# Half-tile signalling of the modulated activations (DVE to PE to ACT/DVE to PE), and the place of the gated transpose in the SwiGLU loop

A Trainium2 kernel in raw Bass, reviewed for correctness before it was run.

## The reference

~~~python
import jax, jax.numpy as jnp
from jax import lax
import numpy as np
D_MODEL = 1024
BATCH = 1
SEQ = 256
DEPTH = 2
CHUNK = 64
HEAD_DIM = 64
SB_HEADS = 4
SB_WIDTH = SB_HEADS * HEAD_DIM
SB_BLOCK = 128
POOL_WINDOWS = (2, 4, 8, 16)
N_POOL_GROUPS = len(POOL_WINDOWS)
POOL_GROUP = 64
POOL_WIDTH = N_POOL_GROUPS * POOL_GROUP
SW_Q_HEADS = 8
SW_KV_HEADS = 2
SW_GROUP = SW_Q_HEADS // SW_KV_HEADS
SW_WINDOW = 128
SW_WINDOW_CHUNKS = SW_WINDOW // CHUNK
SW_Q_WIDTH = SW_Q_HEADS * HEAD_DIM
SW_KV_WIDTH = SW_KV_HEADS * HEAD_DIM
ROPE_THETA = 10000.0
IN_SPLITS = (SB_WIDTH, SB_WIDTH, SB_WIDTH, POOL_WIDTH, SW_Q_WIDTH, SW_KV_WIDTH, SW_KV_WIDTH)
IN_COLS = sum(IN_SPLITS)
SPLIT_POINTS = tuple(int(v) for v in np.cumsum(IN_SPLITS)[:-1])
N_BRANCH = 3
D_FF = 2816
N_EXPERTS = 8
TOP_K = 2
D_FF_EXPERT = 3584
MOE_BLOCK = 256
N_DENSE = (DEPTH + 1) // 2
N_MOE = DEPTH // 2
LN_EPS = 1e-5
DEEPNORM_ALPHA = (2 * DEPTH) ** 0.25
DEEPNORM_BETA = (8 * DEPTH) ** -0.25
kernel_name = 'hybrid_streaming_sb_pool_swa_moe_trunk'
def normalize(x):
    xf = x.astype(jnp.float32)
    mu = jnp.mean(xf, axis=-1, keepdims=True)
    var = jnp.mean(jnp.square(xf - mu), axis=-1, keepdims=True)
    return ((xf - mu) * lax.rsqrt(var + LN_EPS)).astype(x.dtype)
def layer_norm(x, g, b):
    return normalize(x) * g + b
def ada_modulation(c, w, b):
    m = jax.nn.silu(c) @ w + b
    shift, scale, gate = jnp.split(m, 3, axis=-1)
    return shift[:, None], scale[:, None], gate[:, None]
def rotary(t, pos):
    half = HEAD_DIM // 2
    inv_freq = jnp.power(ROPE_THETA, -jnp.arange(half, dtype=jnp.float32) / half)
    ang = pos.astype(jnp.float32)[:, None] * inv_freq[None, :]
    cos = jnp.cos(ang)[None, :, None, :]
    sin = jnp.sin(ang)[None, :, None, :]
    tf = t.astype(jnp.float32)
    t1, t2 = tf[..., :half], tf[..., half:]
    return jnp.concatenate([t1 * cos - t2 * sin, t2 * cos + t1 * sin], axis=-1).astype(t.dtype)
def stick_breaking_attention(q, k, v):
    b, s, h, d = q.shape
    n_blk = s // SB_BLOCK
    kf = k.astype(jnp.float32)
    vf = v.astype(jnp.float32)
    q_blocks = q.astype(jnp.float32).reshape(b, n_blk, SB_BLOCK, h, d).transpose(1, 0, 2, 3, 4)
    key_pos = jnp.arange(s)
    def one_block(args):
        q_blk, blk = args
        query_pos = blk * SB_BLOCK + jnp.arange(SB_BLOCK)
        past = key_pos[None, :] < query_pos[:, None]
        z = jnp.einsum('bqhd,bkhd->bhqk', q_blk, kf) * (HEAD_DIM ** -0.5)
        log_keep = jnp.where(past, jax.nn.log_sigmoid(-z), 0.0)
        log_rest = lax.cumsum(log_keep, axis=3, reverse=True) - log_keep
        log_w = jnp.where(past, z + log_keep + log_rest, -jnp.inf)
        return jnp.einsum('bhqk,bkhd->bqhd', jnp.exp(log_w), vf)
    out = lax.map(one_block, (q_blocks, jnp.arange(n_blk)))
    return out.transpose(1, 0, 2, 3, 4).reshape(b, s, h * d).astype(q.dtype)
def multiscale_pool(u, w_pool, pool_scale):
    b, s, _ = u.shape
    uf = u.astype(jnp.float32)
    count_pos = jnp.arange(s, dtype=jnp.float32)[None, :, None] + 1.0
    groups = []
    for g, win in enumerate(POOL_WINDOWS):
        ug = uf[..., g * POOL_GROUP:(g + 1) * POOL_GROUP]
        csum = jnp.cumsum(ug, axis=1)
        lagged = jnp.pad(csum, ((0, 0), (win, 0), (0, 0)))[:, :s]
        groups.append((csum - lagged) / jnp.minimum(count_pos, win) - ug)
    pooled = jnp.stack(groups, axis=2)
    mixed = jnp.einsum('bsgc,gce->bsge', pooled, w_pool)
    return (mixed.reshape(b, s, POOL_WIDTH) * pool_scale).astype(u.dtype)
def sliding_window_sink_attention(q, k, v, sinks):
    b, s = q.shape[:2]
    n_chunk = s // CHUNK
    back = SW_WINDOW_CHUNKS - 1
    qc = q.astype(jnp.float32).reshape(b, n_chunk, CHUNK, SW_KV_HEADS, SW_GROUP, HEAD_DIM)
    def band(t):
        tc = t.astype(jnp.float32).reshape(b, n_chunk, CHUNK, SW_KV_HEADS, HEAD_DIM)
        tp = jnp.pad(tc, ((0, 0), (back, 0), (0, 0), (0, 0), (0, 0)))
        return jnp.concatenate([tp[:, j:j + n_chunk] for j in range(back + 1)], axis=2)
    kb, vb = band(k), band(v)
    slot_chunk = jnp.arange(n_chunk)[:, None] - back + jnp.repeat(jnp.arange(back + 1), CHUNK)[None, :]
    valid = slot_chunk >= 0
    scores = jnp.einsum('bnqhgd,bnkhd->bnhgqk', qc, kb) * (HEAD_DIM ** -0.5)
    scores = jnp.where(valid[None, :, None, None, None, :], scores, -jnp.inf)
    sink = jnp.broadcast_to(sinks.astype(jnp.float32).reshape(SW_KV_HEADS, SW_GROUP)[None, None, :, :, None, None],
                            scores.shape[:-1] + (1,))
    probs = jax.nn.softmax(jnp.concatenate([scores, sink], axis=-1), axis=-1)[..., :-1]
    out = jnp.einsum('bnhgqk,bnkhd->bnqhgd', probs, vb)
    return out.reshape(b, s, SW_Q_WIDTH).astype(q.dtype)
def token_mixer(h, pos, w_in, w_pool, pool_scale, sinks, w_gate, w_branch_a, w_branch_b, w_branch_c, w_out):
    b, s, _ = h.shape
    qa, ka, va, u, qc, kc, vc = jnp.split(h @ w_in, SPLIT_POINTS, axis=-1)
    def heads(t, n):
        return t.reshape(b, s, n, HEAD_DIM)
    y_a = stick_breaking_attention(heads(qa, SB_HEADS), heads(ka, SB_HEADS), heads(va, SB_HEADS))
    y_b = multiscale_pool(u, w_pool, pool_scale)
    y_c = sliding_window_sink_attention(rotary(heads(qc, SW_Q_HEADS), pos), rotary(heads(kc, SW_KV_HEADS), pos),
                                        heads(vc, SW_KV_HEADS), sinks)
    g_a, g_b, g_c = jnp.split(jax.nn.sigmoid(h @ w_gate), N_BRANCH, axis=-1)
    merged = g_a * (y_a @ w_branch_a) + g_b * (y_b @ w_branch_b) + g_c * (y_c @ w_branch_c)
    return merged @ w_out
def swiglu(h, w1, w3, w2):
    return (jax.nn.silu(h @ w1) * (h @ w3)) @ w2
def moe_swiglu(h, w_router, b_router, w1, w3, w2):
    b, s, d = h.shape
    n_tok = b * s
    xf = h.reshape(n_tok, d)
    logits = (xf @ w_router).astype(jnp.float32) + b_router.astype(jnp.float32)
    top_logit, top_idx = lax.top_k(logits, TOP_K)
    top_w = jax.nn.softmax(top_logit, axis=-1)
    e_flat = top_idx.reshape(-1)
    w_flat = top_w.reshape(-1)
    tok_flat = jnp.repeat(jnp.arange(n_tok, dtype=jnp.int32), TOP_K)
    order = jnp.argsort(e_flat)
    e_sorted, tok_sorted, w_sorted = e_flat[order], tok_flat[order], w_flat[order]
    counts = jnp.bincount(e_flat, length=N_EXPERTS)
    padded = (counts + MOE_BLOCK - 1) // MOE_BLOCK * MOE_BLOCK
    start = jnp.cumsum(counts) - counts
    padded_end = jnp.cumsum(padded)
    padded_start = padded_end - padded
    dest = padded_start[e_sorted] + jnp.arange(n_tok * TOP_K) - start[e_sorted]
    n_rows = n_tok * TOP_K + N_EXPERTS * MOE_BLOCK
    n_blk = n_rows // MOE_BLOCK
    row_tok = jnp.zeros((n_rows,), jnp.int32).at[dest].set(tok_sorted)
    row_w = jnp.zeros((n_rows,), jnp.float32).at[dest].set(w_sorted)
    blk_exp = jnp.clip(jnp.searchsorted(padded_end, jnp.arange(n_blk) * MOE_BLOCK, side='right'), 0, N_EXPERTS - 1)
    def expert_block(args):
        toks, e = args
        xb = xf[toks]
        return (jax.nn.silu(xb @ w1[e]) * (xb @ w3[e])) @ w2[e]
    out = lax.map(expert_block, (row_tok.reshape(n_blk, MOE_BLOCK), blk_exp))
    y = jnp.zeros((n_tok, d), jnp.float32).at[row_tok].add(out.reshape(n_rows, d).astype(jnp.float32) * row_w[:, None])
    return y.reshape(b, s, d).astype(h.dtype)
def setup_inputs(seed: int = 0) -> dict:
    key = jax.random.key(seed)
    keys = iter(jax.random.split(key, 32))
    def normal(shape, std):
        return jax.random.normal(next(keys), shape, jnp.float32) * std
    L, D = DEPTH, D_MODEL
    beta = DEEPNORM_BETA
    in_gains = (1.0, 1.0, beta, beta, 1.0, 1.0, beta)
    col_gain = jnp.concatenate([jnp.full((w,), g, jnp.float32) for w, g in zip(IN_SPLITS, in_gains)])
    return {
        'x': normal((BATCH, SEQ, D), 1.0),
        'c': normal((BATCH, D), 1.0),
        'w_mod_mix': normal((L, D, 3 * D), 0.2 * D ** -0.5),
        'b_mod_mix': normal((L, 3 * D), 0.02),
        'w_in': normal((L, D, IN_COLS), D ** -0.5) * col_gain,
        'w_pool': normal((L, N_POOL_GROUPS, POOL_GROUP, POOL_GROUP), POOL_GROUP ** -0.5),
        'pool_scale': 1.0 + normal((L, POOL_WIDTH), 0.1),
        'sinks': normal((L, SW_Q_HEADS), 0.5),
        'w_gate': normal((L, D, N_BRANCH * D), D ** -0.5),
        'w_branch_a': normal((L, SB_WIDTH, D), beta * SB_WIDTH ** -0.5),
        'w_branch_b': normal((L, POOL_WIDTH, D), beta * POOL_WIDTH ** -0.5),
        'w_branch_c': normal((L, SW_Q_WIDTH, D), beta * SW_Q_WIDTH ** -0.5),
        'w_out': normal((L, D, D), beta * D ** -0.5),
        'ln_mix_g': 1.0 + normal((L, D), 0.02),
        'ln_mix_b': normal((L, D), 0.02),
        'w_mod_ffn': normal((L, D, 3 * D), 0.2 * D ** -0.5),
        'b_mod_ffn': normal((L, 3 * D), 0.02),
        'ffn_w1': normal((N_DENSE, D, D_FF), beta * D ** -0.5),
        'ffn_w3': normal((N_DENSE, D, D_FF), beta * D ** -0.5),
        'ffn_w2': normal((N_DENSE, D_FF, D), beta * D_FF ** -0.5),
        'w_router': normal((N_MOE, D, N_EXPERTS), D ** -0.5),
        'b_router': normal((N_MOE, N_EXPERTS), 0.01),
        'exp_w1': normal((N_MOE, N_EXPERTS, D, D_FF_EXPERT), beta * D ** -0.5),
        'exp_w3': normal((N_MOE, N_EXPERTS, D, D_FF_EXPERT), beta * D ** -0.5),
        'exp_w2': normal((N_MOE, N_EXPERTS, D_FF_EXPERT, D), beta * D_FF_EXPERT ** -0.5),
        'ln_ffn_g': 1.0 + normal((L, D), 0.02),
        'ln_ffn_b': normal((L, D), 0.02),
    }
def reference(x, c, w_mod_mix, b_mod_mix, w_in, w_pool, pool_scale, sinks, w_gate, w_branch_a, w_branch_b,
              w_branch_c, w_out, ln_mix_g, ln_mix_b, w_mod_ffn, b_mod_ffn, ffn_w1, ffn_w3, ffn_w2, w_router,
              b_router, exp_w1, exp_w3, exp_w2, ln_ffn_g, ln_ffn_b):
    pos = jnp.arange(x.shape[1])
    for layer in range(DEPTH):
        shift, scale, gate = ada_modulation(c, w_mod_mix[layer], b_mod_mix[layer])
        h = normalize(x) * (1.0 + scale) + shift
        mix = token_mixer(h, pos, w_in[layer], w_pool[layer], pool_scale[layer], sinks[layer], w_gate[layer],
                          w_branch_a[layer], w_branch_b[layer], w_branch_c[layer], w_out[layer])
        x = layer_norm(DEEPNORM_ALPHA * x + (1.0 + gate) * mix, ln_mix_g[layer], ln_mix_b[layer])
        shift, scale, gate = ada_modulation(c, w_mod_ffn[layer], b_mod_ffn[layer])
        h = normalize(x) * (1.0 + scale) + shift
        i = layer // 2
        if layer % 2 == 0:
            ff = swiglu(h, ffn_w1[i], ffn_w3[i], ffn_w2[i])
        else:
            ff = moe_swiglu(h, w_router[i], b_router[i], exp_w1[i], exp_w3[i], exp_w2[i])
        x = layer_norm(DEEPNORM_ALPHA * x + (1.0 + gate) * ff, ln_ffn_g[layer], ln_ffn_b[layer])
    return x
_drawn_inputs = setup_inputs
def setup_inputs(seed=0):
    import zlib
    import numpy as np
    out = dict(_drawn_inputs(seed))
    spreads = {}
    factors = {'w_mod_mix': 2.789,
     'b_mod_mix': 8.0,
     'pool_scale': 8.0,
     'sinks': 48.845,
     'w_branch_c': 3.845,
     'w_mod_ffn': 2.898,
     'b_mod_ffn': 8.0,
     'b_router': 181.845}
    for name, (base, spread) in spreads.items():
        noise = np.random.default_rng([zlib.crc32(name.encode()), seed]).standard_normal(out[name].shape)
        drawn = base * np.exp(spread * noise) if base else spread * noise
        out[name] = __import__('jax').numpy.asarray(drawn.astype(out[name].dtype))
    for name, factor in factors.items():
        out[name] = (out[name] * factor).astype(out[name].dtype)
    return out
~~~

## The kernel before

This version passed the check below.

Parts that the change does not touch are left out, as marked.

~~~python
from contextlib import ExitStack
import numpy as np
import concourse.bass as bass
from concourse import mybir
F32 = mybir.dt.float32
F32R = mybir.dt.float32r
I32 = mybir.dt.int32
ALU = mybir.AluOpType
ACT = mybir.ActivationFunctionType
AX_X = mybir.AxisListType.X
P = 128
D = 1024
KD = D // P
SEQ = 256
TT = SEQ // P
DEPTH = 2
HD = 64
HALF = HD // 2
SB_HEADS = 4
WINDOWS = (2, 4, 8, 16)
Q_HEADS, KV_HEADS = 8, 2
CHUNK = 64
D_FF, D_FFE, EXPERTS = 2816, 3584, 8
EPS = 1e-5
ALPHA = (2 * DEPTH) ** 0.25
SCALE = HD ** -0.5
FAR = -1e30
BANK = 512
QA, KA, VA, UB, QC, KC, VC = 0, 256, 512, 768, 1024, 1536, 1792
PROJ = 1920
SPILL = WINDOWS[-1]
BAND_W = 2 * P + SPILL
C_IDENT, C_ONES, C_PAST, C_TRI = 0, P, 2 * P, 3 * P
C_BAND = 4 * P
C_COS = C_BAND + len(WINDOWS) * BAND_W
C_SIN = C_COS + TT * HD
C_SWM = C_SIN + TT * HD
C_IOTA = C_SWM + P
CONSTS = C_IOTA + SEQ
# ... lines 40 to 63 left out
RING, SPLIT = 6, 3
PIECE = 2048
IN_PANELS = 4
GATE_PANELS = 3 * D // BANK
MODS = 12
MOD_SHIFT_SCALE = 8
MOD_BEFORE = (4, 5, 6, 7, 8, 12, 13, 14, 17, 18, 21, 22)
# ... lines 71 to 108 left out
MIX = Stretch(mix_stream())
DENSE_PANELS, _dense = ffn_stream(D_FF, True)
DENSE = Stretch(_dense)
EXPERT_PANELS, _expert = ffn_stream(D_FFE, False)
EXPERT = Stretch(_expert)
assert EXPERT.n % RING == 0
LAYER_PIECES = MIX.n + DENSE.n
LAYER_SPLITS = MIX.n_split + DENSE.n_split
BRANCH_ORDER = [(0, 0), (1, 0), (1, 1), (0, 1), (2, 0), (2, 1)]
HW1, HW3 = 4, 5
ROUTE = 0
HALF_P = P // 2
FOLDS = 2 * len(EXPERT_PANELS)
LOGITS = 64
DVE_MIX_STEPS, DVE_DENSE_STEPS, DVE_ROUTE_STEPS = 39, 22, 32
ACT_MIX_STEPS = 2
# ... lines 125 to 131 left out
def trunk(nc, I, consts, out):
    with ExitStack() as ctx:
        def sb(name, shape, dt=F32, scope=ctx):
            return scope.enter_context(nc.sbuf_tensor(name, shape, dt))
        def sem(name):
            return ctx.enter_context(nc.semaphore(name))
# ... lines 138 to 194 left out
        ps = ctx.enter_context(nc.psum_tensor("ps", [P, 8, BANK], F32))
# ... lines 196 to 354 left out
        def _(act):
            A = nc.scalar.activation
            def round_piece(stretch, i, load_base, split_base):
                j = stretch.split_no[i]
                act.wait_ge(raw_loaded[i % RING], load_base[i % RING] + stretch.loads[i])
                act.wait_ge(split_used, split_base + j + 1)
                nc.scalar.copy(w_hi[:, j % SPLIT, :], w_raw[:, i % RING, :]).then_inc(split_hi, 1)
            def stream(stretch, load_base, split_base, after):
# ... lines 363 to 366 left out
                    after(j - SPLIT)
                    round_piece(stretch, i, load_base, split_base)
                for j in range(stretch.n_split - SPLIT, stretch.n_split):
                    after(j)
            def root(n, t):
                act.wait_ge(var_ready, n)
                A(std[:, t:t + 1], veps[:, t:t + 1], ACT.Sqrt).then_inc(std_ready, 1)
            def one_plus_scale(sub, free):
                act.wait_ge(mod_sent, sub + 1)
                for c in range(2):
                    ins = A(bank(free + 2 + c), bank(free + 2 + c), ACT.Identity, bias=1.0)
                ins.then_inc(scale_ready, 1)
            def one_plus_gate(sub, held):
                act.wait_ge(gate_sent, sub + 1)
                for c in range(2):
                    ins = A(gate1[:, c * BANK:(c + 1) * BANK], bank(held + 2 + c), ACT.Identity, bias=1.0)
                ins.then_inc(gate1_ready, 1)
            def round_h(sub, t, held):
                act.wait_ge(hT_sent, sub * TT + t + 1)
                for c in range(2):
                    A(actT_hi[:, 4 * c:4 * c + 4, t * P:(t + 1) * P],
                      bank(held + 2 * t + c).rearrange("p (k q) -> p k q", k=4), ACT.Copy).then_inc(hT_hi_ready, 1)
            def norms(sub, n, free, held, ahead):
                ahead(0)
                root(n + 1, 0)
                ahead(1)
                root(n + 2, 0)
                one_plus_scale(sub, free)
                root(n + 3, 1)
                ahead(2)
                round_h(sub, 0, held)
                root(n + 4, 1)
                one_plus_gate(sub, held)
                round_h(sub, 1, held)
            act.wait_ge(c_loaded, 16)
            A(c_act[:, :], c_act[:, :], ACT.Silu).then_inc(c_ready, 1)
            for t in range(TT):
                root(t + 1, t)
            one_plus_scale(0, 4)
# ... lines 406 to 411 left out
            with act.Fori(0, DEPTH) as layer:
                sbase = layer * LAYER_SPLITS
                chain = Chain(act, act_mix, layer * ACT_MIX_STEPS)
                def used(j):
                    act.wait_ge(split_used, sbase + j + 1 + SPLIT)
                def exp_scores(t):
                    act.wait_ge(sc_ready, layer * 2 + t + 1)
# ... lines 419 to 508 left out
                norms(layer * 2 + 1, layer * 8 + 2, 0, 4,
                      lambda i: round_piece(DENSE, i, [layer * layer_loads[s] + MOD0.landed[s] + MIX.landed[s] for s in range(RING)],
                                            sbase + MIX.n_split))
                def panel_events(stretch, panels, split_base, panel0, blocks, folds=None):
                    first_b = {stretch.split_no[i]: p[1] for i, p in enumerate(stretch.pieces) if p[0] == "B" and p[2] == 0}
                    last = {(p[0], p[1]): stretch.split_no[i] for i, p in enumerate(stretch.pieces) if p[0] != "mod"}
                    last = {v: k for k, v in last.items()}
                    last_turn = stretch.split_no[stretch.pieces.index(("C", len(panels) - 2, last_turn_after(panels)))]
                    def gT_part(p):
                        act.wait_ge(gT_sent, panel0 + p + 1)
                        w = panels[p]
                        for b in range(blocks):
# ... lines 521 to 523 left out
                    def after(j):
                        kind, p = last.get(j, ("", 0))
                        if kind == "A":
                            act.wait_ge(split_used, split_base + j + 1 + SPLIT)
                            if p:
                                act.wait_ge(gated_ready, panel0 + p)
                            w = panels[p]
                            if folds is not None:
# ... lines 532 to 534 left out
                            if folds is not None:
                                act.wait_ge(fold_added, folds + 2 * p + 1)
                                ins = A(silu[0:HALF_P, 1, 0:w], fold[:, 0, 0:w], ACT.Silu)
                            ins.then_inc(silu_ready, 1)
                        if kind == "B" and folds is not None:
                            act.wait_ge(split_used, split_base + j + 1 + SPLIT)
                            A(fold[:, 1, 0:panels[p]], ps[HALF_P:P, HW3 + 2, 0:panels[p]], ACT.Copy).then_inc(fold_copied, 1)
                        if j in first_b and first_b[j]:
# ... lines 543 to 550 left out
                with act.Else():
# ... lines 552 to 578 left out
                    with act.Fori(0, EXPERTS) as e:
                        count = act.value_load(counts_i[0:1, bass.ds(e, 1)], min_val=0, max_val=SEQ)
                        def expert(blocks, packed=False):
                            after = panel_events(EXPERT, EXPERT_PANELS, e * EXPERT.n_split + moe_splits,
                                                 e * len(EXPERT_PANELS) + len(DENSE_PANELS), blocks, e * FOLDS if packed else None)
# ... lines 584 to 598 left out
                            def tail(last):
                                for n in range(SPLIT):
                                    after(EXPERT.n - SPLIT + n)
                                    if n == SPLIT - 1:
                                        act.wait_ge(split_used, e * EXPERT.n_split + (moe_splits + EXPERT.n_split + SPLIT))
                                        for b in range(blocks):
                                            ins = A(hbuf[:, b, 0:BANK], bank(2 * b), ACT.Copy)
# ... lines 606 to 625 left out
        def _(dve):
# ... lines 627 to 667 left out
            def statistics(chain, src, t):
# ... lines 669 to 672 left out
                chain.step(nc.vector.bn_aggr(mv[:, t, :], stats[:, t, :, :].rearrange("p c s -> p (c s)")))
                TS(veps[:, t:t + 1], mv[:, t, 1:2], EPS, None, ALU.add).then_inc(var_ready, 1)
            def inverse_std(chain, n, t):
                dve.wait_ge(std_ready, n)
                chain.step(nc.vector.reciprocal(rstd[:, t:t + 1], std[:, t:t + 1]))
            def halves(t):
                return [hbuf[:, t, c * BANK:(c + 1) * BANK] for c in range(2)]
            def residual(chain, f, t):
                for c, part in enumerate(halves(t)):
                    ins = TTn(part, f(t, c), gate1[:, c * BANK:(c + 1) * BANK], ALU.mult)
                chain.step(ins)
                for c, part in enumerate(halves(t)):
                    ins = STT(part, x[:, t, c * BANK:(c + 1) * BANK], ALPHA, part, ALU.mult, ALU.add)
                chain.step(ins)
            def layer_norm(chain, t):
                chain.step(STT(hbuf[:, t, :], hbuf[:, t, :], mv[:, t, 0:1], lnrow[:, 0, :], ALU.subtract, ALU.mult))
                return STT(x[:, t, :], hbuf[:, t, :], rstd[:, t:t + 1], lnrow[:, 1, :], ALU.mult, ALU.add)
            def modulate(chain, t, free):
                for c, part in enumerate(halves(t)):
                    ins = STT(part, x[:, t, c * BANK:(c + 1) * BANK], mv[:, t, 0:1], bank(free + 2 + c), ALU.subtract, ALU.mult)
                chain.step(ins)
                for c, part in enumerate(halves(t)):
                    ins = STT(part, part, rstd[:, t:t + 1], bank(free + c), ALU.mult, ALU.add)
                ins.then_inc(h_ready, 1)
            def rest_of_h(sub, t, held):
                for c in range(2):
                    dve.wait_ge(hT_hi_ready, sub * 4 + 2 * t + c + 1)
                    at = (slice(None), slice(4 * c, 4 * c + 4), slice(t * P, (t + 1) * P))
                    TTn(actT_lo[at], bank(held + 2 * t + c).rearrange("p (k q) -> p k q", k=4), actT_hi[at].bitcast(F32),
                        ALU.subtract).then_inc(hT_lo_ready, 1)
            def norms(chain, sub, n, free, held, f, f_done, n_ln, ahead):
                ahead(0)
                dve.wait_ge(gate1_ready, sub)
                f_done(0)
                residual(chain, f, 0)
                statistics(chain, hbuf, 0)
                dve.wait_ge(ln_loaded, n_ln)
                inverse_std(chain, n + 1, 0)
                chain.step(layer_norm(chain, 0))
                statistics(chain, x, 0)
                ahead(1)
                f_done(1)
                residual(chain, f, 1)
                statistics(chain, hbuf, 1)
                inverse_std(chain, n + 2, 0)
                dve.wait_ge(scale_ready, sub + 1)
                modulate(chain, 0, free)
                inverse_std(chain, n + 3, 1)
# ... lines 721 to 747 left out
            with dve.Fori(0, DEPTH) as layer:
# ... lines 749 to 761 left out
                def rotate(t):
# ... lines 763 to 770 left out
                    step(TTn(tb[:, :, HALF:HD], v[:, :, 0:HALF], sin[:, :, HALF:HD].broadcast_to([P, n, HALF]), ALU.mult))
                    TTn(v, ta, tb, ALU.add).then_inc(rope_ready, 1)
                    dve.wait_ge(rope_ready, layer * 2 + t + 1)
                def shift_scores(t):
# ... lines 775 to 784 left out
                def divide_scores(t):
# ... lines 786 to 788 left out
                    step(nc.vector.reciprocal(rden, den))
                    TTn(scores[:, :, :], scores[:, :, :], rden.unsqueeze(2).broadcast_to([P, 8, P]), ALU.mult).then_inc(prob_ready, 1)
                def gated_branch(n, br, first_bank):
                    for t in range(TT):
                        gate = gates[:, t, br * D + n * BANK:br * D + (n + 1) * BANK]
# ... lines 794 to 798 left out
                def after(j):
                    if j == 8:
                        dve.wait_ge(softplus_ready, layer + 1)
                        step(STT(soft, z[:, :], 0.0, soft, ALU.max, ALU.add))
                        TTn(s0[:, :, 0:P], s0[:, :, 0:P], past4, ALU.mult)
                        TTn(s1, s1, past4, ALU.mult).then_inc(soft_ready, 1)
                    if j == 6:
                        dve.wait_ge(proj_ready, layer * 8 + 8)
# ... lines 807 to 814 left out
                    if j == 10:
                        dve.wait_ge(expw_ready, layer + 1)
                        TTn(z0[:, :, 0:P], z0[:, :, 0:P], past4, ALU.mult)
                        TTn(z1, z1, past4, ALU.mult).then_inc(w_ready, 1)
                    if j == 12:
                        shift_scores(0)
# ... lines 821 to 828 left out
                    if j == 19:
                        dve.wait_ge(gate_ready, layer * 12 + 12)
                        yT_rest(1)
                        dve.wait_ge(split_used, sbase + 20 + SPLIT)
                        gated_branch(0, 0, 0)
                        gated_branch(0, 1, 2)
# ... lines 835 to 837 left out
                    if j == 20:
                        dve.wait_ge(split_used, sbase + 21 + SPLIT)
                        gated_branch(1, 1, 0)
                        gated_branch(1, 0, 4)
# ... lines 842 to 844 left out
                    if j in (22, 23):
# ... lines 846 to 848 left out
                        TTn(actT_lo[part].rearrange("p k (t q) -> p t k q", t=TT),
                            ps[:, 2 - 2 * n:4 - 2 * n, :].rearrange("p t (k q) -> p t k q", k=4),
                            actT_hi[part].bitcast(F32).rearrange("p k (t q) -> p t k q", t=TT), ALU.subtract).then_inc(mT_lo_ready, 1)
                    if j in (21, 22):
                        n = j - 21
                        dve.wait_ge(split_used, sbase + j + 1 + SPLIT)
                        gated_branch(n, 2, 2 - 2 * n)
                        for t in range(TT):
                            TTn(hbuf[:, t, n * BANK:(n + 1) * BANK], gate_columns(n, 0, t), gate_columns(n, 2, t), ALU.add).then_inc(merged_ready, 1)
                def yT_rest(c):
                    dve.wait_ge(yT_hi_ready, layer * 2 + c + 1)
                    part = (slice(None), slice(4 * c, 4 * c + 4), slice(None))
                    TTn(actT_lo[part], yT[part], actT_hi[part].bitcast(F32), ALU.subtract).then_inc(yT_lo_ready, 1)
                layer_loads = [MIX.landed[s] + DENSE.landed[s] for s in range(RING)]
                stream(MIX, [layer * layer_loads[s] + MOD0.landed[s] for s in range(RING)], sbase,
                       layer * LAYER_PIECES + MOD0.n, layer * (6 * MODS) + 3 * MODS, layer * 2 + 1, after)
                norms(chain, layer * 2 + 1, layer * 8 + 2, 0, 4, lambda t, c: bank(4 + 2 * t + c),
                      lambda t: dve.wait_ge(split_used, sbase + (MIX.n_split + SPLIT)) if t else dve.wait_ge(out_sent, layer + 1),
                      layer * 64 + 32,
                      lambda i: rest_of_piece(DENSE, i, sbase + MIX.n_split))
                assert chain.n == DVE_MIX_STEPS, chain.n
                def panel_events(stretch, panels, split_base, panel0, blocks, folds=None):
# ... lines 871 to 884 left out
                    def after(j):
# ... lines 886 to 889 left out
                        if kind in ("A", "B") and folds is not None:
                            m = "AB".index(kind)
                            dve.wait_ge(fold_copied, folds + 2 * p + m + 1)
                            TTn(fold[:, m, 0:w], fold[:, m, 0:w], ps[0:HALF_P, (HW1, HW3)[m] + 2, 0:w], ALU.add).then_inc(fold_added, 1)
                        if kind == "B":
                            dve.wait_ge(split_used, split_base + j + 1 + SPLIT)
                            dve.wait_ge(silu_ready, panel0 + p + 1)
                            for b in range(1 if folds is not None else blocks):
                                ins = TTn(gated[:, b, 0:w], silu[:, b, 0:w], ps[:, HW3 + 2 * b, 0:w], ALU.mult)
# ... lines 899 to 905 left out
                with dve.If(layer < 1):
# ... lines 907 to 909 left out
                    norms(chain, 2, 6, 4, 0, lambda t, c: bank(2 * t + c),
                          lambda t: dve.wait_ge(split_used, LAYER_SPLITS + SPLIT) if t else dve.wait_ge(y_sent, 1), 64,
                          lambda i: rest_of_piece(MIX, i, LAYER_SPLITS))
                    assert chain.n == DVE_DENSE_STEPS, chain.n
                with dve.Else():
# ... lines 915 to 936 left out
                    largest(rest, m2, is2)
                    TTn(sel, is1, is2, ALU.add).then_inc(sel_ready, 1)
                    TTn(gap, m2, m1, ALU.subtract).then_inc(gap_ready, 1)
                    dve.wait_ge(e2_ready, 1)
# ... lines 941 to 976 left out
                    with dve.Fori(0, EXPERTS) as e:
                        count = dve.value_load(counts_i[0:1, bass.ds(e, 1)], min_val=0, max_val=SEQ)
                        def expert(blocks, packed=False):
                            after = panel_events(EXPERT, EXPERT_PANELS, e * EXPERT.n_split + moe_splits,
                                                 e * len(EXPERT_PANELS) + len(DENSE_PANELS), blocks, e * FOLDS if packed else None)
# ... lines 982 to 993 left out
                            def tail(last):
                                for n in range(SPLIT):
                                    after(EXPERT.n - SPLIT + n)
                                    if n == SPLIT - 1:
                                        dve.wait_ge(split_used, e * EXPERT.n_split + (moe_splits + EXPERT.n_split + SPLIT))
                                        for b in range(blocks):
                                            ins = nc.vector.tensor_copy(hbuf[:, b, BANK:D], bank(2 * b + 1))
# ... lines 1001 to 1005 left out
                                for t in range(TT):
                                    for c in range(2):
                                        dve.wait_ge(scattered, e * 4 + 2 * t + c + 1)
                                        part = yacc[:, t, c * BANK:(c + 1) * BANK]
                                        TTn(part, part, bank(2 * t + c), ALU.add).then_inc(added, 1)
                                if not last:
                                    second_block(e + 1, e + 2)
# ... lines 1013 to 1028 left out
                        statistics(chain, hbuf, t)
                    for t in range(TT):
                        inverse_std(chain, 15 + t, t)
                        layer_norm(chain, t).then_inc(x_ready, 1)
                    assert chain.n == DVE_ROUTE_STEPS, chain.n
        @block.tensor
        def _(pe):
            MM, TR = nc.tensor.matmul, nc.tensor.transpose
            def product(to, hi, lo, w_h, w_l, first, last):
                MM(to, hi, w_h, start=first, stop=False)
                MM(to, hi, w_l, start=False, stop=False)
                return MM(to, lo, w_h, start=False, stop=last)
            def packed_product(to, packed, _, w_h, w_l, first, last):
                MM(to, packed, w_h, start=first, stop=False)
                return MM(to, packed, w_l, start=False, stop=last)
            def split_piece(j, k, n, width):
                at = slice(k * width + n, k * width + n + min(width, BANK))
                return w_hi[:, j % SPLIT, at], w_lo[:, j % SPLIT, at]
            def transposed(t, first_bank, signal):
                for k in range(KD):
                    ins = TR(ps[:, first_bank + k // 4, (k % 4) * P:(k % 4 + 1) * P], hbuf[:, t, k * P:(k + 1) * P], ident)
                ins.then_inc(signal, 1)
            def send_modulation(free):
                for q in range(4):
                    ins = MM(bank(free + q), ones, mod_acc[:, q * BANK:(q + 1) * BANK], start=True, stop=True)
                ins.then_inc(mod_sent, 1)
            def open_sublayer(sub, free, held, gate_pieces=None):
                send_modulation(free)
                pe.wait_ge(h_ready, sub * TT + 1)
                transposed(0, held, hT_sent)
                if gate_pieces is not None:
                    pe.wait_ge(piece_used, gate_pieces + RING)
                for q in range(2):
                    ins = MM(bank(held + 2 + q), ones, mod_acc[:, (4 + q) * BANK:(5 + q) * BANK], start=True, stop=True)
                ins.then_inc(gate_sent, 1)
            def second_tile(sub, held):
                pe.wait_ge(h_ready, sub * TT + 2)
                pe.wait_ge(gate1_ready, sub + 1)
                transposed(1, held + 2, hT_sent)
            def open_tile(sub, t):
                pe.wait_ge(hT_hi_ready, sub * 4 + 2 * t + 2)
                pe.wait_ge(hT_lo_ready, sub * 4 + 2 * t + 2)
            def chunk(k, t):
                return actT_hi[:, k, t * P:(t + 1) * P], actT_lo[:, k, t * P:(t + 1) * P]
            pe.wait_ge(cst_loaded, 16)
            pe.wait_ge(piece_used, MOD_SHIFT_SCALE + RING)
            open_sublayer(0, 4, 0, MOD0.n)
            with pe.Fori(0, DEPTH) as layer:
                pbase = layer * LAYER_PIECES + MOD0.n
                def project(j, n, h, width=BANK, tiles=range(TT)):
                    ks = range(4 * h, 4 * h + 4) if width == BANK else range(KD)
                    for t in tiles:
                        for k in ks:
                            w = split_piece(j, k - ks[0], 0, width)
                            ins = product(bank(2 * t + n % 2, width), *chunk(k, t), *w, k == 0, k == KD - 1)
                    if TT - 1 in tiles:
                        ins.then_inc(split_used, 1)
                def stick_scores():
                    pe.wait_ge(aT_ready, layer * 2 + 2)
                    for h in range(SB_HEADS):
# ... lines 1089 to 1184 left out
                        ins.then_inc(cT_sent, 1)
                    if j == 11:
                        stick_values()
                    if j == 12:
                        pe.wait_ge(cT_ready, layer * 3 + 3)
                        band_scores(0)
                        pool_windows()
                    if j == 13:
                        pool_mix()
                    if j == 14:
                        turn_probs(0)
                    if j == 15:
                        band_values(0)
                        band_scores(1)
                    if j == 17:
                        turn_probs(1)
                    if j == 18:
                        band_values(1)
                open_tile(layer * 2, 0)
                for i in range(SPLIT):
                    pe.wait_ge(piece_used, pbase + i + 1 + RING)
                    project(i, *MIX.pieces[i][1:], tiles=[0])
                    if i == 1:
                        second_tile(layer * 2, 0)
                open_tile(layer * 2, 1)
                for i in range(SPLIT):
                    project(i, *MIX.pieces[i][1:], tiles=[1])
                for i, piece in enumerate(MIX.pieces):
                    if piece[0] == "mod" or i < SPLIT:
                        continue
                    j = MIX.split_no[i]
                    kind, n, h = piece
                    pe.wait_ge(piece_used, pbase + i + 1 + RING)
                    if kind == "in":
                        if n >= 2 and h == 0:
                            pe.wait_ge(proj_ready, layer * 8 + 2 * (n - 1))
                        project(j, n, h, BANK if n < 3 else BANK // 2)
                    elif kind == "gate":
                        if j == 13:
                            pe.wait_ge(small_loaded, layer * 64 + 64)
                            pe.wait_ge(pooled_ready, layer + 1)
                        if h == 0:
                            if n < 2:
                                pe.wait_ge(proj_ready, layer * 8 + 6 + 2 * n)
                            else:
                                pe.wait_ge(gate_ready, layer * 12 + 2 * (n - 1))
                        project(j, n, h)
                    elif kind == "branch":
# ... lines 1233 to 1243 left out
                        for br, ks, first_bank, read in groups:
                            if read:
                                pe.wait_ge(branch_read, layer * 6 + read)
                            for t in range(TT):
                                for k in ks:
                                    ins = product(bank(first_bank + t), *chunk(k, t), *split_piece(j, k % 4, 0, BANK), k == ks[0], k == ks[-1])
                                    if j == 22 and t == 1 and k == 5:
                                        merged_T(0)
                        ins.then_inc(split_used, 1)
                    elif h == 0:
                        if n == 0:
# ... lines 1255 to 1258 left out
                        for t in range(TT):
                            ins = project_out(j, n, h, t)
                        ins.then_inc(split_used, 1)
                        if n == 0:
                            merged_T(1)
                    elif n == 0:
                        continue
                    else:
                        pe.wait_ge(mT_hi_ready, layer * 2 + 2)
                        pe.wait_ge(mT_lo_ready, layer * 2 + 2)
                        for t in range(TT):
                            for m in range(2):
                                ins = project_out(j - 1 + m, m, h, t)
                                if t == TT - 1:
                                    ins.then_inc(split_used, 1)
                            if t == 0:
                                ins.then_inc(out_sent, 1)
                    after(j)
                open_sublayer(layer * 2 + 1, 0, 4)
                def swiglu(stretch, panels, piece_base, panel0, blocks, e=None, turn_places=None, packed=False):
                    def turn(p):
                        pe.wait_ge(gated_ready, panel0 + p + 1)
                        for b in range(blocks):
                            n = HALF_P if b and packed else P
                            for c in range(panels[p] // P):
                                ins = TR(ps[:, HW1 + 2 * b, c * P:c * P + n], gated[0:n, b, c * P:(c + 1) * P], ident[0:n, 0:n])
                        ins.then_inc(gT_sent, 1)
                    def up(j, kind, h, width, b):
                        ks = range(4 * h, 4 * h + 4) if width == BANK else range(KD)
                        for k in ks:
                            ins = (packed_product if b and packed else product)(
                                bank({"A": HW1, "B": HW3}[kind] + 2 * b, width), *chunk(k, b), *split_piece(j, k - ks[0], 0, width),
                                k == 0, k == KD - 1)
                        return ins
                    def down(j, p, h, b):
                        for c in range(2):
                            k = 2 * h + c
                            for n in range(2):
                                ins = (packed_product if b and packed else product)(
                                    bank(2 * b + n), gT_hi[:, b, k, :], gT_lo[:, b, k, :], *split_piece(j, c, n * BANK, D),
                                    p == 0 and k == 0, p == len(panels) - 1 and k == panels[p] // P - 1)
                        return ins
                    if e is None:
                        for b in range(blocks):
                            open_tile(1, b)
                            for i in range(SPLIT):
                                kind, p, h = stretch.pieces[i]
                                pe.wait_ge(piece_used, piece_base + i + 1 + RING)
                                ins = up(i, kind, h, panels[p], b)
                                if b == blocks - 1:
                                    ins.then_inc(split_used, 1)
                                if b == 0 and i == 1:
                                    second_tile(1, 4)
                    for i, (kind, p, *rest) in enumerate(stretch.pieces):
                        if kind == "mod" or (e is None and i < SPLIT):
                            continue
                        j, h = stretch.split_no[i], rest[0]
                        width = panels[p]
                        pe.wait_ge(piece_used, piece_base + i + 1 + RING)
                        if kind in "AB":
                            if kind == "A" and p == 1 and h == 0:
                                pe.wait_ge(silu_ready, panel0 + 1)
                            if kind == "B" and p and h == 0:
                                pe.wait_ge(gated_ready, panel0 + p)
                            for b in range(blocks):
                                ins = up(j, kind, h, width, b)
                            ins.then_inc(split_used, 1)
                            if turn_places and kind == "B" and h == 1 and p == 0:
                                turn_places()
                            if kind == "B" and h == 0 and p:
                                pe.wait_ge(silu_ready, panel0 + p + 1)
                                turn(p - 1)
                        else:
                            if turn_places and p == 0 and h == 0:
                                pe.wait_ge(place_ready, e + 1)
                            if h == 0:
                                pe.wait_ge(gT_hi_ready, panel0 + p + 1)
                                pe.wait_ge(gT_lo_ready, panel0 + p + 1)
                            if e is None and j == stretch.n_split - 2:
                                continue
                            if e is None and j == stretch.n_split - 1:
                                for b in range(blocks):
                                    ins = down(j - 1, p - 1, 1, b)
                                    if b == blocks - 1:
                                        ins.then_inc(split_used, 1)
                                    ins = down(j, p, h, b)
                                    ins.then_inc(split_used if b == blocks - 1 else y_sent, 1)
                                continue
                            for b in range(blocks):
                                ins = down(j, p, h, b)
                            ins.then_inc(split_used, 1)
                            if p == len(panels) - 2 and h == last_turn_after(panels):
                                turn(p + 1)
                with pe.If(layer < 1):
                    swiglu(DENSE, DENSE_PANELS, MOD0.n + MIX.n, 0, 2)
                    pe.wait_ge(piece_used, LAYER_PIECES + MOD0.n + RING)
                    open_sublayer(2, 4, 0)
                with pe.Else():
                    second_tile(3, 4)
                    open_tile(3, 0)
                    open_tile(3, 1)
                    pe.wait_ge(rt_lo, 1)
                    for k in range(KD):
                        ins = product(ps[0:EXPERTS, ROUTE, 0:SEQ], w_rt_hi[:, k, :], w_rt_lo[:, k, :], actT_hi[:, k, :], actT_lo[:, k, :],
                                      k == 0, k == KD - 1)
                    ins.then_inc(logitsT_sent, 1)
                    pe.wait_ge(logitsT_ready, 1)
                    for t in range(TT):
                        ins = TR(ps[:, ROUTE + 1, LOGITS + t * EXPERTS:LOGITS + (t + 1) * EXPERTS], place[0:EXPERTS, 0, t * P:(t + 1) * P],
                                 ident[0:EXPERTS, 0:EXPERTS])
                    ins.then_inc(logits_sent, 1)
                    pe.wait_ge(sel_ready, 1)
                    sel = rt[:, 5]
                    to = ps[:, ROUTE + 1, :]
                    MM(to[:, 0:8], past, sel[:, 0, :], start=True, stop=True)
                    MM(to[:, 8:16], past, sel[:, 1, :], start=True, stop=False)
                    MM(to[:, 8:16], ones, sel[:, 0, :], start=False, stop=True)
                    MM(to[:, 16:24], ones, sel[:, 0, :], start=True, stop=False)
                    MM(to[:, 16:24], ones, sel[:, 1, :], start=False, stop=True).then_inc(pos_sent, 1)
# ... lines 1378 to 1380 left out
                    def gather(b, n):
                        for part, first_bank, signal in ((h_hi, 4, gathered_hi), (h_lo, 6, gathered_lo)):
                            for k in range(KD):
                                to = ps[:, first_bank + k // 4, (k % 4) * P:(k % 4 + 1) * P]
                                for t in range(TT):
                                    ins = MM(to, part[:, t, k * P:(k + 1) * P], pick[:, t, b * P:(b + 1) * P], start=t == 0, stop=t == 1)
                            ins.then_inc(signal[b], 1)
                    def second_block(e, n):
                        with pe.If(pe.value_load(counts_i[0:1, bass.ds(e, 1)], min_val=0, max_val=SEQ) > P):
# ... lines 1390 to 1398 left out
                    with pe.Fori(0, EXPERTS) as e:
                        count = pe.value_load(counts_i[0:1, bass.ds(e, 1)], min_val=0, max_val=SEQ)
                        def expert(blocks, packed=False):
                            if packed:
                                pe.wait_ge(packed_ready, e + 1)
# ... lines 1404 to 1437 left out
_INS = ['x', 'c', 'w_mod_mix', 'b_mod_mix', 'w_in', 'w_pool', 'pool_scale', 'sinks', 'w_gate', 'w_branch_a',
        'w_branch_b', 'w_branch_c', 'w_out', 'ln_mix_g', 'ln_mix_b', 'w_mod_ffn', 'b_mod_ffn', 'ffn_w1', 'ffn_w3',
        'ffn_w2', 'w_router', 'b_router', 'exp_w1', 'exp_w3', 'exp_w2', 'ln_ffn_g', 'ln_ffn_b']
def kernel(**inputs):
# ... lines 1442 to 1447 left out
    for name in _INS:
        a = _np.ascontiguousarray(inputs[name])
        arrays[f"in_{name}_dram"] = a
        args[name] = nc.dram_tensor(f"in_{name}_dram", a.shape, _mybir.dt.from_np(a.dtype), kind="ExternalInput").ap()
    table = constants()
    arrays["constants_dram"] = table
    consts = nc.dram_tensor("constants_dram", table.shape, _mybir.dt.float32, kind="ExternalInput").ap()
    out = nc.dram_tensor("out_dram", (1, SEQ, D), _mybir.dt.float32, kind="ExternalOutput").ap()
# ... lines 1456 to 1459 left out
~~~

## The change

The modulated activations of each 128-token tile are handed over in two 512-column halves instead of whole. DVE signals each half of `hbuf`, PE transposes and signals it, ACT rounds it, and the first projection pieces wait only for the contraction half that they use. In the SwiGLU loop the transpose of the previous panel's gated values moves to right after block 0's first "B" product. Its evacuation can then overlap block 1's product. The arithmetic stays the same.

~~~diff
--- before.py
+++ after.py
@@ -381,10 +381,10 @@
                 for c in range(2):
                     ins = A(gate1[:, c * BANK:(c + 1) * BANK], bank(held + 2 + c), ACT.Identity, bias=1.0)
                 ins.then_inc(gate1_ready, 1)
             def round_h(sub, t, held):
-                act.wait_ge(hT_sent, sub * TT + t + 1)
                 for c in range(2):
+                    act.wait_ge(hT_sent, sub * 4 + 2 * t + c + 1)
                     A(actT_hi[:, 4 * c:4 * c + 4, t * P:(t + 1) * P],
                       bank(held + 2 * t + c).rearrange("p (k q) -> p k q", k=4), ACT.Copy).then_inc(hT_hi_ready, 1)
             def norms(sub, n, free, held, ahead):
                 ahead(0)
@@ -691,10 +691,9 @@
                 for c, part in enumerate(halves(t)):
                     ins = STT(part, x[:, t, c * BANK:(c + 1) * BANK], mv[:, t, 0:1], bank(free + 2 + c), ALU.subtract, ALU.mult)
                 chain.step(ins)
                 for c, part in enumerate(halves(t)):
-                    ins = STT(part, part, rstd[:, t:t + 1], bank(free + c), ALU.mult, ALU.add)
-                ins.then_inc(h_ready, 1)
+                    STT(part, part, rstd[:, t:t + 1], bank(free + c), ALU.mult, ALU.add).then_inc(h_ready, 1)
             def rest_of_h(sub, t, held):
                 for c in range(2):
                     dve.wait_ge(hT_hi_ready, sub * 4 + 2 * t + c + 1)
                     at = (slice(None), slice(4 * c, 4 * c + 4), slice(t * P, (t + 1) * P))
@@ -1043,32 +1042,32 @@
                 return MM(to, packed, w_l, start=False, stop=last)
             def split_piece(j, k, n, width):
                 at = slice(k * width + n, k * width + n + min(width, BANK))
                 return w_hi[:, j % SPLIT, at], w_lo[:, j % SPLIT, at]
-            def transposed(t, first_bank, signal):
-                for k in range(KD):
-                    ins = TR(ps[:, first_bank + k // 4, (k % 4) * P:(k % 4 + 1) * P], hbuf[:, t, k * P:(k + 1) * P], ident)
-                ins.then_inc(signal, 1)
+            def h_transposed(sub, t, first_bank):
+                for c in range(2):
+                    pe.wait_ge(h_ready, sub * 4 + 2 * t + c + 1)
+                    for k in range(4):
+                        ins = TR(ps[:, first_bank + c, k * P:(k + 1) * P], hbuf[:, t, (4 * c + k) * P:(4 * c + k + 1) * P], ident)
+                    ins.then_inc(hT_sent, 1)
             def send_modulation(free):
                 for q in range(4):
                     ins = MM(bank(free + q), ones, mod_acc[:, q * BANK:(q + 1) * BANK], start=True, stop=True)
                 ins.then_inc(mod_sent, 1)
             def open_sublayer(sub, free, held, gate_pieces=None):
                 send_modulation(free)
-                pe.wait_ge(h_ready, sub * TT + 1)
-                transposed(0, held, hT_sent)
+                h_transposed(sub, 0, held)
                 if gate_pieces is not None:
                     pe.wait_ge(piece_used, gate_pieces + RING)
                 for q in range(2):
                     ins = MM(bank(held + 2 + q), ones, mod_acc[:, (4 + q) * BANK:(5 + q) * BANK], start=True, stop=True)
                 ins.then_inc(gate_sent, 1)
             def second_tile(sub, held):
-                pe.wait_ge(h_ready, sub * TT + 2)
                 pe.wait_ge(gate1_ready, sub + 1)
-                transposed(1, held + 2, hT_sent)
-            def open_tile(sub, t):
-                pe.wait_ge(hT_hi_ready, sub * 4 + 2 * t + 2)
-                pe.wait_ge(hT_lo_ready, sub * 4 + 2 * t + 2)
+                h_transposed(sub, 1, held + 2)
+            def open_tile(sub, t, c):
+                pe.wait_ge(hT_hi_ready, sub * 4 + 2 * t + c + 1)
+                pe.wait_ge(hT_lo_ready, sub * 4 + 2 * t + c + 1)
             def chunk(k, t):
                 return actT_hi[:, k, t * P:(t + 1) * P], actT_lo[:, k, t * P:(t + 1) * P]
             pe.wait_ge(cst_loaded, 16)
             pe.wait_ge(piece_used, MOD_SHIFT_SCALE + RING)
@@ -1199,16 +1198,18 @@
                     if j == 17:
                         turn_probs(1)
                     if j == 18:
                         band_values(1)
-                open_tile(layer * 2, 0)
                 for i in range(SPLIT):
+                    if i < 2:
+                        open_tile(layer * 2, 0, i)
                     pe.wait_ge(piece_used, pbase + i + 1 + RING)
                     project(i, *MIX.pieces[i][1:], tiles=[0])
                     if i == 1:
                         second_tile(layer * 2, 0)
-                open_tile(layer * 2, 1)
                 for i in range(SPLIT):
+                    if i < 2:
+                        open_tile(layer * 2, 1, i)
                     project(i, *MIX.pieces[i][1:], tiles=[1])
                 for i, piece in enumerate(MIX.pieces):
                     if piece[0] == "mod" or i < SPLIT:
                         continue
@@ -1299,10 +1300,11 @@
                                     p == 0 and k == 0, p == len(panels) - 1 and k == panels[p] // P - 1)
                         return ins
                     if e is None:
                         for b in range(blocks):
-                            open_tile(1, b)
                             for i in range(SPLIT):
+                                if i < 2:
+                                    open_tile(1, b, i)
                                 kind, p, h = stretch.pieces[i]
                                 pe.wait_ge(piece_used, piece_base + i + 1 + RING)
                                 ins = up(i, kind, h, panels[p], b)
                                 if b == blocks - 1:
@@ -1321,14 +1323,15 @@
                             if kind == "B" and p and h == 0:
                                 pe.wait_ge(gated_ready, panel0 + p)
                             for b in range(blocks):
                                 ins = up(j, kind, h, width, b)
-                            ins.then_inc(split_used, 1)
+                                if b == blocks - 1:
+                                    ins.then_inc(split_used, 1)
+                                if kind == "B" and h == 0 and p and b == 0:
+                                    pe.wait_ge(silu_ready, panel0 + p + 1)
+                                    turn(p - 1)
                             if turn_places and kind == "B" and h == 1 and p == 0:
                                 turn_places()
-                            if kind == "B" and h == 0 and p:
-                                pe.wait_ge(silu_ready, panel0 + p + 1)
-                                turn(p - 1)
                         else:
                             if turn_places and p == 0 and h == 0:
                                 pe.wait_ge(place_ready, e + 1)
                             if h == 0:
@@ -1354,10 +1357,10 @@
                     pe.wait_ge(piece_used, LAYER_PIECES + MOD0.n + RING)
                     open_sublayer(2, 4, 0)
                 with pe.Else():
                     second_tile(3, 4)
-                    open_tile(3, 0)
-                    open_tile(3, 1)
+                    open_tile(3, 0, 1)
+                    open_tile(3, 1, 1)
                     pe.wait_ge(rt_lo, 1)
                     for k in range(KD):
                         ins = product(ps[0:EXPERTS, ROUTE, 0:SEQ], w_rt_hi[:, k, :], w_rt_lo[:, k, :], actT_hi[:, k, :], actT_lo[:, k, :],
                                       k == 0, k == KD - 1)
~~~

## The check

The check is the build for the chip, then a run in the instruction-level simulator with its race detector on. The run must end, and the outputs must be finite and agree with the reference within bounds. The ways it can end:

A. it passes
B. a data race: two accesses to the same memory (SBUF, PSUM or DRAM) that nothing orders, a PSUM bank conflict among them
C. a semaphore race: a wait that different increments can meet, or an increment or clear that is not ordered with a wait and can change what the wait sees
D. deadlock or hang: instructions wait on each other for ever, whether the build finds the cycle, the simulator stops, or the run times out
E. NaN or inf turns up in an output or on the way
F. wrong values: finite, but they differ from the reference by more than the check allows
G. a read of memory that was never written or still holds another tile's data, or an access out of bounds
H. the build refuses the kernel: no space, an operand or instruction that the hardware rules do not allow, or a check of the builder such as low-precision accumulation
I. the chip stops the program with an error

## The review, before the run

**Counts of `h_ready` and `hT_sent`.**
- `modulate` now increments `h_ready` once per half, so four per sublayer. `h_transposed` waits for `sub * 4 + 2 * t + c + 1`. For sub 3 that gives 13, 14 for tile 0 and 15, 16 for tile 1.
- `hT_sent` rises once per half, and `round_h` waits for the same formula.
- All visible increments of `h_ready` come from DVE and all visible increments of `hT_sent` from PE, each in program order. No visible wait can be met by a different increment.
- `chain.step` calls are untouched, so the step asserts still hold.

**PSUM banks under the finer `open_tile`.** This is the main hazard, because the projections overwrite the banks that hold transposed h.
- Mixer, held = 0: the halves of tile 0 lie in banks 0 and 1, those of tile 1 in banks 2 and 3. `project` writes `bank(2 * t + n % 2)`.
- Piece 0 (n=0, h=0) overwrites bank 0 or 2 after the c=0 waits on both `hT_hi_ready` and `hT_lo_ready`. ACT and DVE have therefore both finished with that bank.
- Piece 1 writes the same bank, and piece 2 (n=1) writes bank 1 or 3. Both come after the c=1 waits.
- Dense, held = 4: "A" goes to banks 4 and 6 (the c=0 halves) and "B" to banks 5 and 7 (the c=1 halves). "B" first appears at i=2, after both waits.
- Router: `open_tile(3, 0, 1)` and `open_tile(3, 1, 1)` wait for 14 and 16, the old values.

**SBUF overlap.**
- Piece 0 reads k = 0..3 of `actT_hi` and `actT_lo` while ACT and DVE may write k = 4..7. These are disjoint.
- PE reads `hbuf[:, t, 0:512]` while DVE writes 512..1023. These are disjoint too.
- Overwriting `actT` from the previous sublayer is safe. `hT_sent` for c=0 follows every earlier matmul in PE order.

**Earlier first transpose.** It writes `held` after only half of tile 0's h is ready. In `norms`, `residual(chain, f, 1)` precedes `modulate(chain, 0, free)` and ends in a chain step. All four old output banks have been read by then. The gate matmuls into `held + 2` and `held + 3` still follow the c=1 wait. `second_tile` still waits for `gate1_ready` before it overwrites those banks.

**The moved `turn(p - 1)`.**
- It writes banks 4 and 6 after `silu_ready >= panel0 + p + 1`. In packed mode that also covers the DVE fold read of bank 6, because ACT waits for `fold_added` first.
- Block 0's open sum is in bank 5 and block 1's starts in bank 7. The transposes clear written-bits only in banks 4 and 6, so no partial sum is lost.
- With one block, b=0 is also the last block, and the order equals the old one.

**Deadlock through the moved wait.** Block 1's product and its `split_used` now follow the SiLU of panel p.
- ACT issues that SiLU in `after(jA)`, just before rounding piece jA+3. By then it has rounded jA+2, which needs only piece jA-1 used.
- Its other wait, `gated_ready` at `panel0 + p`, is one that PE has already passed.
- The packed DVE addition sits at the same place in its stream. Nothing there needs the "B" piece in progress.

**Overwriting `gated`.** DVE writes panel p after the last "B" increment. For the 256-wide last dense panel (2816 = 5·512 + 256) the only "B" piece used to signal before the transpose. It now signals after it, so the order is tighter. `gT_hi` and `gT_lo` are still overwritten only after earlier down products, by PE order.

**Numerics.** The products and the order of every sum are the same. No first write disappears.

**Least trust.** An omitted section could still use an old `h_ready` or `hT_sent` count, for instance the DMA that reloads `lnrow`, or it could call the removed `transposed`. An old threshold would pass too early and give a race; a leftover call would stop the build. ACT and DVE work after `norms` is protected anyway, since `round_h` and `rest_of_h` order it after the last half. Every visible use was converted.

Chances: A 0.84, B 0.07, C 0.01, D 0.03, E 0.005, F 0.015, G 0.01, H 0.015, I 0.005.

Forecast: A.

## The result

The version passed the check.

## Why

The shown result is a pass, and the earlier version passed too. No run with a part left out is shown, so the accounts of slips below are reasoned from the code and not run.

**Counts.** `modulate` now signals each half with `.then_inc(h_ready, 1)`, so a sublayer raises the semaphore by four. The wait `pe.wait_ge(h_ready, sub * 4 + 2 * t + c + 1)` asks for 1 to 4 in sublayer 0 and 13 to 16 in sublayer 3. PE raises `hT_sent` at the same rate, and `round_h` waits with the same formula. Had one side kept `sub * TT + t + 1`, then in sublayer 3 the wait for tile 0 would ask for 7. Twelve increments from sublayers 0 to 2 would already stand there, so it would pass too early.

**Transposed h under the first products.** `project` overwrites the bank that held half 0 of the same tile. `open_tile(layer * 2, 0, i)` waits for both `hT_hi_ready` and `hT_lo_ready`. The second matters most, because `rest_of_h` reads the PSUM bank on DVE after ACT has read it. With the `hT_hi_ready` wait alone, PE could write a bank that DVE still reads.

From i = 1 on, both halves of the tile have been waited for. Only piece 0 runs on half 0 alone, and `ks = range(4 * h, 4 * h + 4) if width == BANK else range(KD)` confines it to k = 0..3 when it is a full-width panel with h = 0. A 256-wide first panel would have read k = 4..7 too early. The panel list stands in lines left out; the pass agrees with a full-width first panel.

**First transpose into `held`.** PE now transposes after half of tile 0. The old sublayer output lay in the same four banks, but `residual(chain, f, 1)` comes before `modulate(chain, 0, free)` in DVE order. Both tiles have thus been read before the first `h_ready` of the sublayer.

**Moved `turn(p - 1)`.** It transposes into banks 4 and 6, while block 0's open "B" sum lies in bank 5 and block 1's starts later in bank 7. A clear of written-bits covers only its own bank, as the skill's PSUM page states, so block 0's sum survives. `pe.wait_ge(silu_ready, panel0 + p + 1)` comes before it, so ACT has read the "A" products of both blocks; in the packed case ACT first waits for `fold_added`. Had `turn` written into bank 5, block 0's open sum could have been overwritten.

**Wait in the middle of a piece.** With two blocks, PE now waits for the SiLU before it signals `split_used` for the current "B" piece; with one block the signal still comes first. Call the last "A" piece of the panel jA. ACT runs `after(jA)` before it rounds jA + 3. The last piece it rounded, jA + 2, needs only jA − 1 used, since `split_used` waits carry the offset `SPLIT`. No printed wait closes on the current piece. A SiLU placed after a rounding that needed the current piece would have deadlocked.

**Not settled.** The router's counts choose the one-block, packed and two-block paths. Nothing shown says which of these the run took. No timing is shown, so the gain is open as well.

## On a chip

A chip run would still have to show the timing gain and any expert path that the run's token counts did not take; this rests on the code. The new overlap, PE writing one half's bank while ACT or DVE reads the other's, uses different banks, which the skill's PSUM page reports as clean on trn2. No run on a chip is shown.

## The review in hindsight

The forecast was right. Two steps decided it. One was the bank-by-bank check of the finer `open_tile`: "ACT and DVE have therefore both finished with that bank." The other was the count for the moved wait, that ACT "has rounded jA+2, which needs only piece jA-1 used", which closed the deadlock suspicion with numbers instead of by analogy with the old order.

One real flaw is small. The review states as fact that '"B" first appears at i=2' and that piece 0 has n=0 and h=0. The lines that build the piece lists are left out, so this was inferred. A weaker fact would have carried most of the argument: every piece from i = 1 on has waited for both halves, so only piece 0's width, half and bank need to be known.

The doubt about left-out users of the old counts was fairly marked as open, and the pass agrees with there being no stale one that does harm on the path that ran.

## What to carry to other kernels

When a signal is split into finer ones, rewrite every wait to the new rate and put real numbers in for the last trip, since a threshold left at the old rate passes early. Then ask of each early consumer which parts it reads and which bank it overwrites, and wait for every engine that reads that bank. When a wait moves to before a signal, walk the other engine's stream up to the awaited increment and check that no step on the way needs the delayed signal.
